# A change to a kernel

A Trainium2 kernel in raw Bass. Each change is traced through the code before it is run; then its result is given, and at the end why.

## The inputs

From the reference program:

~~~python
D_MODEL = 1024
BATCH = 1
SEQ = 512
DEPTH = 2
SSM_GROUP = 16
N_GROUPS = D_MODEL // SSM_GROUP
SSM_STATE = 64
N_HEADS = 16
HEAD_DIM = D_MODEL // N_HEADS
ATTN_DIM = N_HEADS * HEAD_DIM
D_FF = 4 * D_MODEL
Q_BLOCK = 128
N_A_LAYERS = DEPTH // 2
N_B_LAYERS = DEPTH - N_A_LAYERS
RMS_EPS = 1e-6
DT_MIN = 1e-3
DT_MAX = 1e-1
DEPTH_2 = 1
MEM_LEN = 256
DIFF_HEADS = 8
DIFF_HEAD_DIM = 64
DIFF_V_DIM = 2 * DIFF_HEAD_DIM
DIFF_QK_WIDTH = DIFF_HEADS * 2 * DIFF_HEAD_DIM
DIFF_WIDTH = DIFF_HEADS * DIFF_V_DIM
CONV_WIDTH = D_MODEL
CONV_K = 3
MEM_HEADS = 4
MEM_HEAD_DIM = 256
MEM_WIDTH = MEM_HEADS * MEM_HEAD_DIM
N_BRANCH = 3
D_FF_2 = 4 * D_MODEL
NORM_EPS = 1e-6
MASK_VALUE = -1e30
SPLIT_SIZES = (DIFF_QK_WIDTH, DIFF_QK_WIDTH, DIFF_WIDTH, 3 * CONV_WIDTH, MEM_WIDTH, N_BRANCH * D_MODEL)
SPLIT_POINTS = tuple(int(v) for v in np.cumsum(SPLIT_SIZES)[:-1])
PROJ_WIDTH = int(sum(SPLIT_SIZES))
_drawn_inputs = setup_inputs
def setup_inputs(seed=0):
    out = dict(first_inputs(seed))
    for name, value in second_inputs(seed + 1).items():
        if name != "x":
            out[name + "_2"] = value
    return out
def setup_inputs(seed=0):
    import zlib
    import numpy as np
    out = dict(_drawn_inputs(seed))
    spreads = {}
    factors = {'ssm_a_re': 64.0,
     'norm_mem_g_2': 8.0,
     'q_norm_g_2': 6.577,
     'k_norm_g_2': 6.163,
     'lam_k1_2': 2.997,
     'lam_q2_2': 24.141,
     'lam_k2_2': 64.0,
     'subln_g_2': 11.855,
     'mq_norm_g_2': 8.0,
     'mk_norm_g_2': 8.0,
     'norm_mlp_g_2': 3.802}
    for name, (base, spread) in spreads.items():
        noise = np.random.default_rng([zlib.crc32(name.encode()), seed]).standard_normal(out[name].shape)
        drawn = base * np.exp(spread * noise) if base else spread * noise
        out[name] = __import__('jax').numpy.asarray(drawn.astype(out[name].dtype))
    for name, factor in factors.items():
        out[name] = (out[name] * factor).astype(out[name].dtype)
    return out
~~~

## The kernel

This version passes the check below. Parts that the changes do not touch are left out, as marked.

~~~python
import math
from contextlib import ExitStack
import numpy as np
import concourse.bass as bass
from concourse import mybir
F32 = mybir.dt.float32
F32R = mybir.dt.float32r
ACT = mybir.ActivationFunctionType
ALU = mybir.AluOpType
AX = mybir.AxisListType
P = 128
D = 1024
L = 512
KC = D // P
# ... lines 15 to 17 left out
EPS = 1e-6
G = 64
GC = 16
NS = 64
CH = P // GC
NK = L // CH
GB = 8
BATCHES = G // GB
SB = 16
SI = NK // SB
ZP = 4
PARTS = [0, 2 * GB, 6 * GB, G]
# ... lines 30 to 33 left out
ML = 256
MB = ML // P
STAGES = [("glu", 16)]
# ... lines 37 to 44 left out
FIRST, COUNT, NSLAB = {}, dict(STAGES), 0
for _n, _c in STAGES:
    FIRST[_n] = NSLAB
    NSLAB += _c
RAW = 4
MEM_SLABS, MEM_PAIRS, MEM_ROWS = 16, 8, 4
VECS = ["mlp0", "mix1", "kv", "mlp1", "final", "mix_2", "memg", "mlp_2", "cw0", "cw1", "cw2", "bg0", "bg1", "bg2"]
COLS = ["bf", "qg", "kg", "sub", "mq0", "mq1", "mk0", "mk1", "sgn"]
# ... lines 53 to 55 left out
class Slab:
    def __init__(self, at, idx, it, body):
        self.at, self.idx, self.it, self.body = at, idx, it, body
    def done(self, d=0):
        n = self.at + d + 1
        return n if self.it is None else self.it * self.body + n
    def raw_full(self, d=0):
        n = 16 * ((self.at + d) // RAW + 1)
        return n if self.it is None else self.it * (16 * self.body // RAW) + n
    def chunk(self, per=1):
        n = self.idx // per
        return n if self.it is None else self.it * (self.body // per) + n
class Counts:
    def __init__(self):
        self.n, self.it, self.per = {}, None, {}
    def up(self, sem, by=1):
        self.n[sem] = self.n.get(sem, 0) + by
        return self.now(sem)
    def now(self, sem, d=0):
# ... lines 75 to 77 left out
    before = {s: cnt.n.get(s, 0) for s in per}
    with eng.Fori(0, times) as it:
        cnt.it, cnt.per = it, per
        yield it
        cnt.it, cnt.per = None, {}
# ... lines 83 to 85 left out
def slabs(eng, cnt, name, per, body=4, peel=0):
    first, count = FIRST[name], COUNT[name]
    if first + count == NSLAB:
        peel = count // body
    for s in range(min(peel * body, count)):
        yield Slab(first + s, s, None, 0)
    turns = count // body - peel
    if count % body or turns < 2:
        for s in range(peel * body, count):
            yield Slab(first + s, s, None, 0)
        return
    for it in loop(eng, cnt, turns, per):
        for s in range(body):
            yield Slab(first + peel * body + s, peel * body + s, it, body)
def two_blocks(nc, a):
    ctx = ExitStack()
    base = 16512
    KB = 1024
    def at(name, off, shape, dt=F32):
        return nc.alloc_sbuf_tensor_at(name, [P] + list(shape), dt, offset=base + off)
    R = at("resid", 0, [KC, L])
    raw = at("w_raw", 16 * KB, [RAW, D])
    WH = at("w_hi", 32 * KB, [2, D], F32R)
    WL = at("w_lo", 40 * KB, [2, D], F32R)
# ... lines 110 to 113 left out
    QH, QL = at("q_hi", P3 * KB, [KC, L], F32R), at("q_lo", (P3 + 16) * KB, [KC, L], F32R)
# ... lines 115 to 137 left out
    so = 48 * KB
    def ss(name, nbytes, shape, dt=F32):
        nonlocal so
        so += nbytes
        assert so <= 192 * KB, so
        return at(name, so - nbytes, shape, dt)
    U = ss("ssm_u", G * NK * 4, [G, NK])
    V = ss("ssm_v", G * NK * 4, [G, NK])
    S = ss("ssm_s", G * NK * 4, [G, NK])
    soS = so - G * NK * 4
    Bre, Bim = (at(n, soS + i * G * GC * 4, [G, GC]) for i, n in enumerate(("b_re", "b_im")))
    Cre, Cim, B0, DK = (at(n, i * G * GC * 4, [G, GC]) for i, n in enumerate(("c_re", "c_im", "b_0", "d_diag")))
    CL = ss("ssm_cl", G * CH * GC * 4, [G, CH, GC])
# ... lines 151 to 165 stand in the diff
    LR, LI = at("lam_re", soT, [CH + 1, G]), at("lam_im", soT + 2304, [CH + 1, G])
    LT = at("lam_t", soL, [4, G])
    ZB = at("z_b", P1 * KB, [KC, L])
    so = 192 * KB
# ... lines 170 to 178 left out
    T, T2, SQ, ACC, PSQ = (sm(n, [L]) for n in ("t", "t2", "sq", "acc", "psq"))
    VAL = at("val", (P2 + 28) * KB, [L])
    ident = sm("ident", [P])
# ... lines 182 to 185 left out
    VECT, COLT = sm("vecs", [len(VECS), KC]), sm("cols", [len(COLS)])
    vec = {n: VECT[:, i, :] for i, n in enumerate(VECS)}
# ... lines 188 to 194 left out
    MRB = at("mem_rms", (P2 + 26) * KB, [ML])
    MSQ = at("mem_sq", (P2 + 27) * KB, [ML])
    MT2, KACC = at("mem_t", P2 * KB, [ML]), at("mem_acc", (P2 + 1) * KB, [ML])
    KSQ = at("mem_k_sq", (P2 + 2) * KB, [2 * ML])
# ... lines 199 to 205 stand in the diff
        return ctx.enter_context(nc.psum_tensor(name, [P, 512], F32))
    with ctx:
        LIN = [pb("lin0"), pb("lin1")]
        SCP = ctx.enter_context(nc.psum_tensor("sc", [P, 2 * 512], F32))
        SC = [SCP[:, 0:512], SCP[:, 512:1024], pb("sc2")]
        CS = [SC[0][:, 0:P], SC[2][:, 0:2 * P], SC[0][:, P:L], SC[1][:]]
        BANKS = ((3,), (2, 0), (1,))
        TRP = ctx.enter_context(nc.psum_tensor("tr", [P, 2 * 512], F32))
        TR = [TRP[:, 0:512], TRP[:, 512:1024], pb("tr2")]
        AUX = TR[2]
        MS = [SC[qb // 2][:, qb % 2 * ML:(qb % 2 + 1) * ML] for qb in range(TB)]
        MO = (SC[2], TR[2])
        XTP, YTP = (LIN[i][:].rearrange("p (j g) -> p j g", j=CH) for i in range(2))
        TW = SCP[:].rearrange("p (g j c) -> p g j c", g=GB, j=CH)
        for i, n in enumerate("fr fi var rms".split()):
            SA[n] = SC[2][:, i * G:(i + 1) * G]
# ... lines 222 to 228 stand in the diff
        s_raw = [sem(f"raw_full{i}") for i in range(RAW)]
        s_hi, s_lo = sem("w_hi_done"), sem("w_lo_done")
        s_used, s_evac = sem("slab_used"), sem("slab_evac")
        s_x, s_hid = sem("x_ready"), sem("hid_ready")
        s_t, s_h = sem("t_ready"), sem("h_ready")
        s_step, s_astep, s_pstep = sem("dve_step"), sem("act_step"), sem("pool_step")
        s_in = [sem(f"in{i}") for i in range(7)]
        s_out = sem("out_written")
        s_ss, s_ms, s_v, s_rt = sem("sumsq_ready"), sem("meansq_ready"), sem("var_ready"), sem("root_ready")
        s_sig, s_sq, s_tp = sem("sig_ready"), sem("square_ready"), sem("transposed")
        s_const = sem("consts_ready")
        s_pad, s_rows, s_frow = sem("fox_padded"), sem("f_rows"), [sem(f"f_ready{par}") for par in range(2)]
        s_qk, s_vt = sem("fox_qk_ready"), sem("fox_v_ready")
        s_dup, s_fold, s_sum = sem("fox_copies"), sem("fox_folded"), sem("fox_summed")
        s_sc, s_mx, s_e, s_p = sem("scores_done"), sem("max_ready"), sem("exp_ready"), sem("probs_ready")
        s_ph, s_pl, s_o, s_oh = sem("probs_hi"), sem("probs_lo"), sem("attn_out"), sem("attn_hi")
# ... lines 245 to 253 stand in the diff
        s_cols, s_me, s_mex = sem("cols_in"), sem("mem_early_in"), sem("mem_scaled")
        s_mw = [sem(f"mem_w{i}") for i in range(RAW)]
        s_mu, s_mread, s_mst, s_kvr = sem("mem_slab_used"), sem("mem_pair_read"), sem("mem_stored"), sem("mem_kv_raw_in")
        s_keym, s_keyr, s_krt, s_kt, s_ksq, s_km, s_kroot, s_kn, s_khi, s_vhi, s_mkv = (sem(n) for n in (
            "key_means", "key_root", "key_rms_ready", "mem_k_scaled", "mem_k_squared", "mem_k_means", "mem_k_root",
            "mem_k_normed", "mem_k_hi", "mem_v_hi", "mem_kv_ready"))
        s_xq, s_xsum, s_xcomb = sem("x_squared"), sem("x_sums_ready"), sem("x_sums_combined")
        s_gfm, s_rnorm = sem("final_mix_ready"), sem("resid_normed")
        maskf = RB[:, 0:P]
        block = ctx.enter_context(nc.Block())
        def toeplitz_rows(eng, b, j):
            eng.dma_start(MT[j * GC:(j + 1) * GC, b % 2, :, :],
                          KP[0:GC, b % 2, :, j:j + CH, :].rearrange("p g j c -> p g (j c)")).then_inc(s_mt[b % 2], 16)
# ... lines 267 to 311 stand in the diff
                             a["z"][h * D // ZP:(h + 1) * D // ZP].rearrange("(n p) t -> p n t", p=P)).then_inc(s_zb[h], 16)
            for h in range(ZP):
# ... lines 314 to 323 stand in the diff
                        sp.wait_ge(s_lo, it * RAW + (s + 1 - RAW))
                        load(s, it * RAW + s, s_raw[s])
            def forget_rows(pair, par):
                h, f = 2 * pair + par, FROW[par]
                if pair:
                    sp.wait_ge(s_sc, 3 * (h - 1))
                else:
                    sp.wait_ge(s_pad, 1)
# ... lines 332 to 335 left out
            first, last = (qkv0 + 6) // RAW * RAW, -(-(qkv0 + 30) // RAW) * RAW
# ... lines 337 to 352 left out
        def _(pe):
            c = Counts()
            def linear(sl, xh, xl, cols=L, mid=None, ready=None, mid_at=3):
                b = (sl.at) % 2
                pe.wait_ge(s_lo, sl.done())
                if sl.at >= 2:
                    pe.wait_ge(s_evac, sl.done(-2))
                out = LIN[b][:, 0:cols]
                for k in range(KC):
                    if ready is not None:
                        pe.wait_ge(s_x, ready(k))
                    if k == mid_at and mid is not None:
                        mid()
                    w = slice(k * P, (k + 1) * P)
                    nc.tensor.matmul(out, WH[:, b, w], xh[:, k, 0:cols], start=(k == 0), stop=False)
                    nc.tensor.matmul(out, WH[:, b, w], xl[:, k, 0:cols], start=False, stop=False)
                    last = nc.tensor.matmul(out, WL[:, b, w], xh[:, k, 0:cols], start=False, stop=(k == KC - 1))
                last.then_inc(s_used, 1)
# ... lines 371 to 373 left out
            def chunks(n=KC, per=1):
                x0 = c.now(s_x)
                c.up(s_x, n)
                return lambda k: x0 + per * (k + 1)
            def stage(name, xh, xl, cols=L, ready=None, norm=False, mid=None, mid_at=3):
                first = ready is not None
                second = None
                for sl in slabs(pe, c, name, {}, peel=int(first)):
                    if second is not None:
                        linear(sl, xh, xl, cols, second, None, 2)
                    else:
                        linear(sl, xh, xl, cols, mid if first else None, ready if first else None, mid_at)
                    second = mean_square if first and norm else None
                    first = False
            mem_at = [0]
            def memory(n):
                for i in range(mem_at[0], mem_at[0] + n):
                    slab, k = divmod(i, KC)
                    pair, half = divmod(slab, 2)
                    bank = MB_OF[pair]
                    if k == 0:
                        pe.wait_ge(s_mw[slab % RAW], 16 * (slab // RAW + 1))
                        if half == 0 and bank in MB_OF[:pair]:
                            pe.wait_ge(s_mread, pair)
                    if slab < MEM_SLABS // 2:
                        last = nc.tensor.matmul(bank[:, half * ML:(half + 1) * ML], raw[:, slab % RAW, k * P:(k + 1) * P], ME[:, k, :],
                                                start=(k == 0), stop=(k == KC - 1))
                    else:
                        for j in range(2 * k, 2 * k + 2):
                            mb, ch = divmod(j, KC)
                            o = mb * ML + half * P
                            last = nc.tensor.matmul(bank[:, o:o + P], ME[:, ch, mb * P:(mb + 1) * P], raw[:, slab % RAW, ch * P:(ch + 1) * P],
                                                    start=(ch == 0), stop=(ch == KC - 1))
                    if k == KC - 1:
                        last.then_inc(s_mu, 1)
                mem_at[0] += n
            pe.wait_ge(s_const, 1)
            for h in range(2):
                pe.wait_ge(s_usq, h + 1)
                for b in range(h * BATCHES // 2, (h + 1) * BATCHES // 2):
                    last = nc.tensor.matmul(AUX[:], bo16, USQ[:, b * GB:(b + 1) * GB, :].rearrange("p g k -> p (g k)"),
# ... lines 415 to 432 stand in the diff
                if b:
                    pe.wait_ge(s_vr, b)
                for g in range(GB):
                    last = nc.tensor.matmul(IN[:, g * NK:(g + 1) * NK], WI[b % 2][:, g, :], U[:, b * GB + g, :],
                                            start=True, stop=True)
                last.then_inc(s_vk, 1)
            transposes(0)
            for b in range(1, BATCHES):
# ... lines 441 to 447 stand in the diff
                if b:
                    pe.wait_ge(s_kp, 2 * b)
                for g in range(GB):
                    at_g = b * GB + g
                    last = nc.tensor.matmul(SCP[0:GC, g * P:(g + 1) * P], B0[:, at_g, :],
                                            CL[:, at_g, :, :].rearrange("p j c -> p (j c)"), start=True, stop=True)
                last.then_inc(s_k, 1)
# ... lines 455 to 469 stand in the diff
                        pe.wait_ge(s_state, part)
                for g in range(GB):
                    at_g = b * GB + g
                    last = nc.tensor.matmul(WB[b][:, g * NK:(g + 1) * NK], CL[:, at_g, :, :].rearrange("p j c -> p (j c)"),
# ... lines 474 to 505 stand in the diff
                buf = [(AH, AL), (QH, QL)]
                for part in ("up0", "up1", "down0", "up2", "down1", "up3", "down2", "down3"):
                    q = int(part[-1])
                    if part[:-1] == "up":
                        stage(f"{name}.{part}", XH, XL, L, ready, True)
                        ready = None
# ... lines 512 to 516 left out
            def to_keys(name, xh, xl, cols=L, blocks=TB, first=None, behind=None):
# ... lines 518 to 523 left out
                for sl in slabs(pe, c, name, {s_x: 4}, peel=1):
                    def mid():
# ... lines 526 to 791 left out
        def _(act):
            c = Counts()
            def split_hi(sl):
                if sl.at + 2 >= NSLAB: return
                b, r = (sl.at + 2) % 2, (sl.at + 2) % RAW
                act.wait_ge(s_raw[r], sl.raw_full(2))
                if sl.at >= 0:
                    act.wait_ge(s_used, sl.done())
                nc.scalar.activation(WH[:, b, :], raw[:, r, :], ACT.Copy).then_inc(s_hi, 1)
# ... lines 801 to 804 left out
            def root(y, ms, per=D, ready=s_ms):
                act.wait_ge(ready, c.up(ready))
                i = PERS.index(per) if per else len(PERS)
                nc.scalar.activation(y, ms, ACT.Abs_reciprocal_sqrt, bias=epsc[:, i:i + 1]).then_inc(s_rt, 1)
                c.up(s_rt)
            def root_and_half_square(y, ms, t, per):
                root(y, ms, per)
                act.wait_ge(s_rt, c.now(s_rt))
# ... lines 813 to 828 stand in the diff
            act.wait_ge(s_in[6], 16)
# ... lines 830 to 863 stand in the diff
                    act.wait_ge(s_vk, b - 1)
                for j in range(2):
                    nc.scalar.activation(WI[b % 2][:, 4 * j:4 * j + 4, :].rearrange("p g n -> p (g n)"), TR[j][:], ACT.Copy).then_inc(s_wi, 1)
            def inflow_read(b):
                act.wait_ge(s_vk, b + 1)
                nc.scalar.activation(V[:, b * GB:(b + 1) * GB, :].rearrange("p g k -> p (g k)"), IN[:], ACT.Copy).then_inc(s_vr, 1)
            inflow_weights(0)
# ... lines 871 to 877 stand in the diff
                if b >= 2:
                    act.wait_ge(s_mt[b % 2], 16 * CH * (b // 2))
                for j in range(2):
                    nc.scalar.activation(KP[0:GC, b % 2, 4 * j:4 * j + 4, CH - 1:, :].rearrange("p g j c -> p g (j c)"),
# ... lines 882 to 899 stand in the diff
            def z_split(h):
# ... lines 901 to 914 stand in the diff
                return t[:, bass.ds(n, 1), :].rearrange("p a t -> p (a t)") if not isinstance(n, int) else t[:, n, :]
            def gain(name, n):
                v = vec[name]
# ... lines 918 to 1067 left out
            for h in range(DH):
# ... lines 1069 to 1082 left out
                nc.scalar.activation(T[:], TR[0][:], ACT.Copy).then_inc(s_oh, 1)
                nc.scalar.activation(SQ[:], TR[0][:], ACT.Square).then_inc(s_sq, 1)
                root_and_half_square(ACC[:], AUX[:], T2[:], 2 * HD)
            dif_out(DH - 1)
            def memory_in(i):
# ... lines 1088 to 1093 stand in the diff
                if i == 2:
                    for h in range(MH):
                        act.dma_start(VR[:, :, 2 * h * P:2 * (h + 1) * P],
                                      a["kv"][MH + h].rearrange("p (b d) -> p b d", b=MB)).then_inc(s_kvr, 16)
# ... lines 1098 to 1165 left out
        def _(dve):
            c = Counts()
            TT, STT, TS = nc.vector.tensor_tensor, nc.vector.scalar_tensor_tensor, nc.vector.tensor_scalar
            def after(ins):
                ins.then_inc(s_step, 1)
                dve.wait_ge(s_step, c.up(s_step))
# ... lines 1172 to 1224 left out
            A_ = SA
# ... lines 1226 to 1239 left out
            for n in (1, 2, 4):
# ... lines 1241 to 1245 left out
                after(TT(dr, ar, lr, ALU.mult))
                after(TT(t, ai, li, ALU.mult))
                after(TT(dr, dr, t, ALU.subtract))
                after(TT(di, ar, li, ALU.mult))
# ... lines 1250 to 1286 stand in the diff
            W_, W_SI = (SA["wr"], SA["wi"]), (SA["w_si_r"], SA["w_si_i"])
            r, i = W_
            for _ in range(SI.bit_length() - 1):
                TT(SA["t0"], r, r, ALU.mult)
                TT(SA["t1"], i, i, ALU.mult)
                after(STT(out=SA["s1"], in0=r, scalar=2.0, in1=i, op0=ALU.mult, op1=ALU.mult))
# ... lines 1293 to 1299 stand in the diff
                c.up(s_step)
                TT(t2[bot], w[1][top], s[top], ALU.mult).then_inc(s_step, 1)
                c.up(s_step)
                after(TT(t1, w[0], s, ALU.mult))
                after(TT(t3, t1, v, ALU.add))
                after(TT(out, t3, t2, ALU.add))
            def in_block(t, i, g=slice(0, G)):
# ... lines 1307 to 1318 stand in the diff
                    cmul_add(in_block(S, i + 1, g), wide(W_, g), in_block(S, i, g), in_block(V, i, g), ST1[:, g], ST2[:, g], ST3[:, g])
                dve.sem_inc(s_state, 1)
            dve.wait_ge(s_yk, BATCHES)
            split_lo(Slab(-2, 0, None, 0))
# ... lines 1323 to 1343 left out
            def mlp(name, next_gain):
                hid = ((AH, AL), (QH, QL))
                for part in ("up0", "up1", "down0", "up2", "down1", "up3", "down2", "down3"):
# ... lines 1347 to 1349 left out
                    for sl in slabs(dve, c, f"{name}.{part}", {s_t: 4, s_h: 4, s_hid: 4} if up else {s_h: 4 * len(next_gain), s_x: 4 * len(next_gain)} if last else {}, peel=int(part == "up0")):
                        dve.wait_ge(s_used, sl.done())
                        n = sl.chunk()
                        if up:
                            first = part == "up0" and sl.idx == 0
# ... lines 1355 to 1726 left out
        def _(pool):
            c = Counts()
            g_ = nc.gpsimd
# ... lines 1730 to 1735 stand in the diff
            after(g_.memset(epsc[:, len(PERS):], EPS * EPS))
            after(g_.memset(bo64[:], 0.0))
            after(g_.memset(bo16, 0.0))
# ... lines 1739 to 1749 left out
            after(g_.memset(bo16, 1.0 / D))
            after(g_.affine_select(out=b16, in_=b16, compare_op=ALU.is_ge, fill=0.0, base=0,
                                   pattern=[[-GC, CH], [0, GC]], channel_multiplier=1))
# ... lines 1753 to 1765 stand in the diff
                def chan(t):
                    return t[:, b * GB:(b + 1) * GB, :].unsqueeze(2).to_broadcast([P, GB, CH, GC])
                clb = CL[:, b * GB:(b + 1) * GB, :, :]
# ... lines 1769 to 1780 stand in the diff
                else:
                    after(g_.tensor_tensor(sq[:, 0:cols], src, src, ALU.mult))
                    after(g_.tensor_tensor(ACC[:, 0:cols], ACC[:, 0:cols], sq[:, 0:cols], ALU.add))
# ... lines 1784 to 1786 left out
            pool.sem_inc(s_ss, 1)
# ... lines 1788 to 1811 left out
def kernel(**inputs):
# ... lines 1813 to 1819 left out
        return np.stack(parts, axis=1).reshape(-1, P, D)
    def mlp(w1, w2):
        up, down = cols(w1), [cols(w2[q * D:(q + 1) * D]) for q in range(QUARTERS)]
        ups = [up[q * KC:(q + 1) * KC] for q in range(QUARTERS)]
        return [ups[0], ups[1], down[0], ups[2], down[1], ups[3], down[2], down[3]]
    glu = cols(x["ssm_w_glu"][0])
# ... lines 1826 to 1829 left out
    part = [win[i * KC:(i + 1) * KC] for i in range(10)]
# ... lines 1831 to 1842 left out
    vecs = dict(mlp0=x["mlp_norm"][0], mix1=x["mix_norm"][1], kv=x["kv_norm"], mlp1=x["mlp_norm"][1],
# ... lines 1844 to 1857 left out
        return np.concatenate([v, v], axis=0)
    g0 = np.tile(x["mix_norm"][0].reshape(G, GC).T, (CH, 1))
    skip = np.zeros((P, G), np.float32)
    skip[0:GC] = x["ssm_d"][0].reshape(G, GC).T
    logdt = np.broadcast_to(x["ssm_log_dt"][0][None, :], (P, G))
    ssm_s = np.concatenate([logdt, twice(x["ssm_a_re"][0]), twice(x["ssm_a_im"][0]), g0, skip], axis=1)
    xs = x["x"][0]
    x_a = xs.reshape(SB, SI, CH, G, GC)[:, :, ::-1].transpose(2, 4, 3, 1, 0).reshape(P, G, NK)
# ... lines 1866 to 1871 stand in the diff
        lamv=np.broadcast_to(lamv[None, :], (P, 4 * HD)),
        mem=x["mem_2"][0].T.reshape(KC, P, ML).transpose(1, 0, 2))
    arrays = {n: np.ascontiguousarray(v) for n, v in arrays.items()}
    aps = {n: nc.dram_tensor(n, v.shape, F32, kind="ExternalInput").ap() for n, v in arrays.items()}
    aps["z"] = nc.dram_tensor("z_scratch", (D, L), F32, kind="Internal").ap()
    aps["kv"] = nc.dram_tensor("kv_scratch", (MEM_PAIRS, P, 2 * ML), F32, kind="Internal").ap()
    aps["out"] = nc.dram_tensor("out", (P, KC, L), F32, kind="ExternalOutput").ap()
# ... lines 1879 to 1881 left out
~~~

## The check

Each version is built for the chip and then run in the instruction-level simulator with its race detector on. The run must end, and the outputs must be finite and agree with the reference within bounds. A version can fail by a data race, a semaphore race, a deadlock, NaN or inf, wrong values, a read of memory that it has not written, or a refusal by the build. The simulator fills memory that was never written with NaN and refuses most reads of bytes that still belong to an earlier tile.

## Change 1, to the kernel above

~~~diff
--- before.py
+++ after.py
@@ -151,15 +151,19 @@
     Y = ss("ssm_y", G * NK * 4, [G, NK])
     USQ = at("ssm_usq", so - 3 * G * NK * 4, [G, NK])
     ME, MST = at("mem_early", so - 8 * KB, [KC, ML]), at("mem_stage", so - 16 * KB, [MEM_ROWS, 2 * ML])
-    WT = at("ssm_wt", 32 * KB, [GB, CH, GC])
+    WT = [at("ssm_wt0", 32 * KB, [GB, CH, GC])]
     WI = [at("ssm_wi0", 36 * KB, [GB, P]), at("ssm_wi1", 44 * KB, [GB, P])]
     MT = at("ssm_mt", 40 * KB, [2, GB, P])
     KP = ss("ssm_kp", 2 * GB * (2 * CH - 1) * GC * 4, [2, GB, 2 * CH - 1, GC])
     BBr, BBi = ss("bb_re", G * GC * 4, [G, GC]), ss("bb_im", G * GC * 4, [G, GC])
+    WT.append(ss("ssm_wt1", GB * CH * GC * 4, [GB, CH, GC]))
+    GR = at("gain_row", so, [G, GC])
     SE, ST1 = at("scan_e", 32 * KB, [G, SB]), at("scan_1", 36 * KB, [G, SB])
     ST2, ST3 = ss("scan_2", G * SB * 4, [G, SB]), ss("scan_3", G * SB * 4, [G, SB])
     XT, YT = ss("pow_x", CH * G * 4, [CH, G]), ss("pow_y", CH * G * 4, [CH, G])
     TC = ss("tmp_c", GB * CH * GC * 4, [GB, CH, GC])
+    MST2 = at("mem_stage2", so - GB * CH * GC * 4, [2, 2 * ML])
+    mem_stage = [MST[:, p % MEM_ROWS, :] for p in range(MEM_PAIRS - 2)] + [MST2[:, p, :] for p in range(2)]
     soT = so
     soL = so - GB * CH * GC * 4 - 2 * CH * G * 4
     assert soT + 4608 <= 192 * KB, soT
@@ -199,7 +203,7 @@
     KEYR, KEYT = at("key_rms", (P2 + 28) * KB, [MB]), at("key_t", (P2 + 28) * KB + 32, [MB])
     SA = {}
     for tile, names in ((T2, "logdt are aim gain skip dt er zr"), (SQ, "th ph sin cos n den"),
-                        (ACC, "t0 t1 wr wi s1 s2 s3 num"), (T, "w_si_r w_si_i rms_a root")):
+                        (ACC, "t0 t1 wr wi s1 s2 s3 num"), (T, "w_si_r w_si_i skip_g rms_a root")):
         for i, n in enumerate(names.split()):
             SA[n] = tile[:, i * G:(i + 1) * G]
     def pb(name):
@@ -222,7 +226,7 @@
         TBA = SCP[:].rearrange("p (g c) -> p g c", c=GC)
         IN = SC[2]
         KEYM = TR[1][:, 0:MB * HD].rearrange("p (b c) -> p b c", b=MB)[:, :, 0]
-        MB_OF = [TR[0], TR[1], TR[0], TR[2], TR[2], SC[2], TR[2], SC[1]]
+        MB_OF = [TR[0], TR[1], TR[2], TR[2], SC[2], TR[2], SC[0], TR[0]]
         WB = (LIN[0], LIN[1], TR[0], TR[1], SC[2], TR[2], SC[0], SC[1])
         def sem(name):
             return ctx.enter_context(nc.semaphore(name))
@@ -245,9 +249,9 @@
         s_tab, s_b0, s_cl, s_wt, s_wtt, s_wi = (sem(n) for n in ("tables_ready", "b0_ready", "cl_ready", "wt_ready", "wt_transposed", "wi_ready"))
         s_k, s_kp, s_vk, s_vr, s_yk = (sem(n) for n in ("kernels_done", "kp_ready", "inflow_done", "inflow_read", "within_done"))
         s_mt = [sem(f"mt_full{i}") for i in range(2)]
-        s_u, s_usq, s_usum, s_ug = (sem(n) for n in ("u_ready", "u_squares", "u_sum", "u_gain"))
+        s_u, s_usq, s_usum = (sem(n) for n in ("u_ready", "u_squares", "u_sum"))
         s_pow, s_xt, s_kd = (sem(n) for n in ("powers_ready", "power_tables", "kp_d_added"))
-        s_mid, s_state, s_y2, s_z = (sem(n) for n in ("block_states_ready", "states_ready", "y2_done", "z_ready"))
+        s_state, s_y2, s_z = (sem(n) for n in ("states_ready", "y2_done", "z_ready"))
         s_zd, s_zb = ([sem(f"{n}{i}") for i in range(ZP)] for n in ("z_dram", "zb_full"))
         s_mg = sem("merged_ready")
         s_memin = sem("mem_in")
@@ -267,45 +271,49 @@
         def z_store(eng, h, j):
             g = slice(h * G // ZP, (h + 1) * G // ZP)
             eng.dma_start(a["z"][h * D // ZP:(h + 1) * D // ZP, j * NK:(j + 1) * NK].rearrange("(g c) k -> c g k", c=GC),
-                          Y[j * GC:(j + 1) * GC, g, :]).then_inc(s_zd[h], 16)
+                          (Y if h < ZP // 2 else V)[j * GC:(j + 1) * GC, g, :]).then_inc(s_zd[h], 16)
         @block.sync
         def _(sp):
             def load(slot, slab, full):
                 sp.dma_start(raw[:, slot, :], a["w"][bass.ds(slab, 1), :, :].rearrange("a p n -> (a p) n")).then_inc(full, 16)
+            sp.dma_start(COLT[:], a["cols"]).then_inc(s_cols, 16)
             sp.wait_ge(s_in[0], 16)
+            for dst, name in ((Bre, "b_re"), (Bim, "b_im")):
+                sp.dma_start(dst[:], a[name]).then_inc(s_in[5], 16)
             sp.dma_start(U[:], a["x_a"]).then_inc(s_in[6], 16)
+            sp.dma_start(VECT[:], a["vecs"]).then_inc(s_in[2], 16)
+            sp.dma_start(GR[:], a["gain_r"]).then_inc(s_in[5], 16)
             sp.dma_start(ME[:], a["mem"]).then_inc(s_me, 16)
-            sp.wait_ge(s_in[5], 32)
+            sp.wait_ge(s_in[5], 48)
             def mem_load(i):
                 if i >= RAW:
                     sp.wait_ge(s_mu, i - RAW + 1)
                 sp.dma_start(raw[:, i % RAW, :], a["w_mem"][i]).then_inc(s_mw[i % RAW], 16)
             def mem_store(p):
                 sp.wait_ge(s_mread, p + 1)
-                sp.dma_start(a["kv"][p], MST[:, p % MEM_ROWS, :]).then_inc(s_mst, 16)
+                sp.dma_start(a["kv"][p], mem_stage[p]).then_inc(s_mst, 16)
             def weights(s):
                 sp.wait_ge(s_mu, MEM_SLABS - RAW + s + 1)
                 load(s, s, s_raw[s])
             for i in range(RAW):
                 mem_load(i)
-            for p in range(MEM_PAIRS - 3):
+            def mem_next(p):
                 for i in range(2):
                     mem_load(RAW + 2 * p + i)
                 mem_store(p)
+            for p in range(3):
+                mem_next(p)
             for b in range(BATCHES):
-                if b == 4:
-                    for i in range(2):
-                        mem_load(MEM_SLABS - 2 + i)
-                    mem_store(MEM_PAIRS - 3)
+                if b in (2, 5, 7):
+                    mem_next((b + 4) // 2)
                 sp.wait_ge(s_kd, b + 1)
                 if b >= 2:
                     sp.wait_ge(s_yk, b - 1)
                 for j in range(CH):
                     toeplitz_rows(sp, b, j)
-            for p in range(2):
-                mem_store(MEM_PAIRS - 2 + p)
-                for i in range(2):
-                    weights(2 * p + i)
+            mem_store(MEM_PAIRS - 2)
+            for i in range(2):
+                weights(i)
             def z_load(h):
                 sp.wait_ge(s_zd[h], 16 * CH)
                 sp.dma_start(ZB[:, h * KC // ZP:(h + 1) * KC // ZP, :],
@@ -314,10 +322,13 @@
                 sp.wait_ge(s_z, (h + 1) * BATCHES // ZP)
                 for j in range(CH // 2 + (h == ZP - 1)):
                     z_store(sp, h, j)
-                if 1 <= h < ZP - 1:
+                if h:
                     z_load(h - 1)
-            for h in range(ZP - 2, ZP):
-                z_load(h)
+            weights(2)
+            z_load(ZP - 1)
+            sp.dma_start(R[:], a["x_b"]).then_inc(s_in[1], 16)
+            weights(3)
+            mem_store(MEM_PAIRS - 1)
             def loads(first, last):
                 with sp.Fori(first // RAW, last // RAW) as it:
                     for s in range(RAW):
@@ -415,18 +426,18 @@
                                             start=(b == 0), stop=(b == BATCHES - 1))
             last.then_inc(s_usum, 1)
             pe.wait_ge(s_mex, KC)
-            memory(48)
+            memory(32)
             pe.wait_ge(s_v, 3)
-            memory(16)
+            memory(2)
             pe.wait_ge(s_u, 1)
             def transposes(b):
                 pe.wait_ge(s_wt, b + 1)
                 if b == 0:
-                    pe.wait_ge(s_mread, 3)
+                    pe.wait_ge(s_mread, 2)
                 if b:
                     pe.wait_ge(s_wi, 2 * b)
                 for g in range(GB):
-                    last = nc.tensor.transpose(TRP[:, g * P:(g + 1) * P], WT[:, g, :, :].rearrange("p j c -> p (j c)"), ident[:])
+                    last = nc.tensor.transpose(TRP[:, g * P:(g + 1) * P], WT[b % 2][:, g, :, :].rearrange("p j c -> p (j c)"), ident[:])
                 last.then_inc(s_wtt, 1)
             def inflow(b):
                 pe.wait_ge(s_wi, 2 * (b + 1))
@@ -441,7 +452,6 @@
                 transposes(b)
                 memory(2)
                 inflow(b - 1)
-            memory(2)
             inflow(BATCHES - 1)
             def kernels(b):
                 pe.wait_ge(s_cl, b + 1)
@@ -455,15 +465,12 @@
             def within(b):
                 pe.wait_ge(s_mt[b % 2], 16 * CH * (b // 2 + 1))
                 if WB[b] in MB_OF:
-                    pe.wait_ge(s_mread, max(p for p in range(MEM_PAIRS) if MB_OF[p] is WB[b]) + 1)
+                    pe.wait_ge(s_mread, max(p for p in range(MEM_PAIRS - 1) if MB_OF[p] is WB[b]) + 1)
                 for g in range(GB):
                     last = nc.tensor.matmul(WB[b][:, g * NK:(g + 1) * NK], MT[:, b % 2, g, :], U[:, b * GB + g, :],
                                             start=(g == 0), stop=False)
                 last.then_inc(s_yk, 1)
             pe.wait_ge(s_b0, 2)
-            def keep_clock(bank, n):
-                for _ in range(n):
-                    nc.tensor.matmul(bank[:], ident[:], U[:, 0:GB, :].rearrange("p g k -> p (g k)"), start=True, stop=True)
             def outflow(b):
                 for part in range(1, len(PARTS)):
                     if b * GB == PARTS[part - 1]:
@@ -474,32 +481,42 @@
                                             S[:, at_g, :], start=False, stop=(g == GB - 1))
                 last.then_inc(s_y2, 1)
             kernels(0)
+            pe.wait_ge(s_vr, BATCHES)
+            memory(4)
             kernels(1)
-            pe.wait_ge(s_vr, BATCHES)
-            memory(8)
-            for b, n in enumerate((4, 4, 5, 5, 6, 0)):
+            for b, n in enumerate((12, 6, 6, 6, 6, 8)):
                 kernels(b + 2)
                 memory(n)
+                if b + 2 == BATCHES - 1:
+                    pe.wait_ge(s_kp, 2 * BATCHES)
+                    memory(4)
                 within(b)
-            pe.wait_ge(s_kp, 2 * BATCHES)
-            memory(6)
-            pe.wait_ge(s_mid, 1)
-            memory(10)
+            memory(12)
             for b in range(2):
                 outflow(b)
+            within(7)
             within(6)
-            pe.wait_ge(s_mread, MEM_PAIRS)
-            keep_clock(WB[7], 4)
-            for b in range(2, 6):
+            for b in range(2, BATCHES):
                 outflow(b)
-            keep_clock(WB[7], 1)
-            within(7)
-            for b in range(6, BATCHES):
-                outflow(b)
-            def glu_wait():
-                pe.wait_ge(s_z, 2)
-                keep_clock(LIN[1], 6)
-            stage("glu", QH, QL, ready=chunks(), mid=glu_wait, mid_at=4)
+            z_ready = chunks()
+            def glu_part(sl, chunks_of):
+                pe.wait_ge(s_lo, sl.done())
+                for k in chunks_of:
+                    pe.wait_ge(s_x, z_ready(k))
+                    w = slice(k * P, (k + 1) * P)
+                    nc.tensor.matmul(LIN[sl.idx][:], WH[:, sl.idx, w], QH[:, k, :], start=(k == 0), stop=False)
+                    nc.tensor.matmul(LIN[sl.idx][:], WH[:, sl.idx, w], QL[:, k, :], start=False, stop=False)
+                    last = nc.tensor.matmul(LIN[sl.idx][:], WL[:, sl.idx, w], QH[:, k, :], start=False, stop=(k == KC - 1))
+                if chunks_of[-1] == KC - 1:
+                    last.then_inc(s_used, 1)
+            pe.wait_ge(s_z, 3)
+            memory(16)
+            for part in (range(0, KC - 2), range(KC - 2, KC)):
+                for i in range(2):
+                    glu_part(Slab(FIRST["glu"] + i, i, None, 0), part)
+            for sl in slabs(pe, c, "glu", {}, peel=1):
+                if sl.idx >= 2 or sl.it is not None:
+                    linear(sl, QH, QL)
             def mlp(name):
                 ready = chunks()
                 hid0 = c.now(s_hid)
@@ -813,16 +830,12 @@
                 nc.scalar.activation(t, y, ACT.Square, scale=0.5 ** 0.5).then_inc(s_rt, 1)
                 c.up(s_rt)
             act.dma_start(T2[:, 0:5 * G], a["ssm_s"]).then_inc(s_in[0], 16)
-            act.dma_start(COLT[:], a["cols"]).then_inc(s_cols, 16)
-            for dst, name in ((Bre, "b_re"), (Bim, "b_im")):
-                act.dma_start(dst[:], a[name]).then_inc(s_in[5], 16)
-            act.dma_start(VECT[:], a["vecs"]).then_inc(s_in[2], 16)
-            for dst, name in ((Cre, "c_re"), (Cim, "c_im")):
-                act.dma_start(dst[:], a[name]).then_inc(s_in[4], 16)
             act.wait_ge(s_in[0], 16)
             nc.scalar.activation(SA["dt"], SA["logdt"], ACT.Exp).then_inc(s_astep, 1)
             act.wait_ge(s_v, c.up(s_v))
             nc.scalar.activation(SA["er"], SA["zr"], ACT.Exp).then_inc(s_astep, 1)
+            for dst, name in ((Cre, "c_re"), (Cim, "c_im")):
+                act.dma_start(dst[:], a[name]).then_inc(s_in[4], 16)
             act.wait_ge(s_v, c.up(s_v))
             nc.scalar.activation(SA["sin"], SA["th"], ACT.Sin).then_inc(s_astep, 1)
             nc.scalar.activation(SA["cos"], SA["ph"], ACT.Sin).then_inc(s_astep, 1)
@@ -830,34 +843,35 @@
             for h in range(2):
                 g = slice(h * G // 2, (h + 1) * G // 2)
                 nc.scalar.activation(USQ[:, g, :], U[:, g, :], ACT.Square).then_inc(s_usq, 1)
-            act.wait_ge(s_in[2], 16)
-            act.wait_ge(s_me, 16)
-            for k in range(KC):
-                nc.scalar.activation(ME[:, k, :], ME[:, k, :], ACT.Copy, scale=vec["memg"][:, k:k + 1]).then_inc(s_mex, 1)
             def mem_read(p):
                 act.wait_ge(s_mu, 2 * (p + 1))
-                if p >= MEM_ROWS:
+                if MEM_ROWS <= p < MEM_PAIRS - 2:
                     act.wait_ge(s_mst, 16 * (p - MEM_ROWS + 1))
-                nc.scalar.activation(MST[:, p % MEM_ROWS, :], MB_OF[p][:], ACT.Copy).then_inc(s_mread, 1)
+                if p == MEM_PAIRS - 2:
+                    act.wait_ge(s_cl, BATCHES)
+                nc.scalar.activation(mem_stage[p], MB_OF[p][:], ACT.Copy).then_inc(s_mread, 1)
             top, bot = slice(0, NS), slice(NS, P)
             act.wait_ge(s_pow, 1)
             for first, x, y in ((0, XT, YT), (1, XTP, YTP)):
+                if first:
+                    act.wait_ge(s_in[2], 16)
+                    act.wait_ge(s_me, 16)
+                    for k in range(KC):
+                        nc.scalar.activation(ME[:, k, :], ME[:, k, :], ACT.Copy, scale=vec["memg"][:, k:k + 1]).then_inc(s_mex, 1)
                 j = slice(first, first + CH)
                 nc.scalar.activation(x[top], LR[top, j, :], ACT.Copy).then_inc(s_xt, 1)
                 nc.scalar.activation(x[bot], LI[bot, j, :], ACT.Copy).then_inc(s_xt, 1)
                 nc.scalar.activation(y[top], LI[top, j, :], ACT.Copy, scale=-1.0).then_inc(s_xt, 1)
                 nc.scalar.activation(y[bot], LR[bot, j, :], ACT.Copy).then_inc(s_xt, 1)
-            mem_read(0)
             root(SA["rms_a"], SA["var"], D, s_v)
             act.wait_ge(s_rt, c.now(s_rt))
             nc.scalar.activation(SA["rms"], SA["rms_a"], ACT.Copy).then_inc(s_rt, 1)
             c.up(s_rt)
-            mem_read(1)
+            mem_read(0)
             act.wait_ge(s_tab, 1)
             for half, src in ((slice(0, NS), BBr), (slice(NS, P), BBi)):
                 nc.scalar.activation(B0[half], src[half], ACT.Copy).then_inc(s_b0, 1)
-            mem_read(2)
-            mem_read(3)
+            mem_read(1)
             def inflow_weights(b):
                 act.wait_ge(s_wtt, b + 1)
                 if b >= 2:
@@ -871,7 +885,7 @@
             for b in range(1, BATCHES):
                 inflow_weights(b)
                 inflow_read(b - 1)
-            mem_read(4)
+            mem_read(2)
             inflow_read(BATCHES - 1)
             def kernels(b):
                 act.wait_ge(s_k, b + 1)
@@ -882,18 +896,13 @@
                                          SC[j][0:GC, :].rearrange("p (g n) -> p g n", g=4), ACT.Copy).then_inc(s_kp, 1)
             for b in range(BATCHES):
                 kernels(b)
-                if b in (3, 6):
-                    mem_read(5 + b // 6)
-            act.wait_ge(s_kd, BATCHES)
-            for i in range(2):
-                act.wait_ge(s_mt[i], 16 * CH * BATCHES // 2)
-            act.dma_start(R[:], a["x_b"]).then_inc(s_in[1], 16)
-            mem_read(MEM_PAIRS - 1)
-            act.wait_ge(s_mst, 16 * MEM_PAIRS)
+                if b in (2, 5, 7):
+                    mem_read((b + 4) // 2)
+            mem_read(6)
             def gelus(h):
                 for b in range(h * BATCHES // ZP, (h + 1) * BATCHES // ZP):
                     act.wait_ge(s_y2, b + 1)
-                    nc.scalar.activation(Y[:, b * GB:(b + 1) * GB, :].rearrange("p g k -> p (g k)"), WB[b][:], ACT.Gelu_apprx_tanh).then_inc(s_z, 1)
+                    nc.scalar.activation((Y if h < ZP // 2 else V)[:, b * GB:(b + 1) * GB, :].rearrange("p g k -> p (g k)"), WB[b][:], ACT.Gelu_apprx_tanh).then_inc(s_z, 1)
                 act.wait_ge(s_z, (h + 1) * BATCHES // ZP)
                 for j in range(CH // 2 + (h == ZP - 1), CH):
                     z_store(act, h, j)
@@ -901,14 +910,15 @@
                 act.wait_ge(s_zb[h], 16)
                 for k in range(h * KC // ZP, (h + 1) * KC // ZP):
                     hi(QH[:, k, :], ZB[:, k, :])
-            for h in range(ZP - 1):
+            act.wait_ge(s_mst, 16 * (MEM_PAIRS - 1))
+            for h in range(ZP):
                 gelus(h)
+            act.wait_ge(s_state, len(PARTS) - 1)
+            split_hi(Slab(-2, 0, None, 0))
             z_split(0)
             z_split(1)
-            act.wait_ge(s_state, len(PARTS) - 1)
-            split_hi(Slab(-2, 0, None, 0))
-            gelus(ZP - 1)
             split_hi(Slab(-1, 0, None, 0))
+            mem_read(MEM_PAIRS - 1)
             z_split(2)
             z_split(3)
             def row(t, n):
@@ -1088,6 +1098,7 @@
                 if i == 0:
                     act.wait_ge(s_evac, FIRST["conv"] + COUNT["conv"])
                     act.wait_ge(s_o, c.now(s_o))
+                    act.wait_ge(s_mst, 16 * MEM_PAIRS)
                     act.dma_start(MX[:], a["mem"]).then_inc(s_memin, 16)
                     for h in range(MH):
                         act.dma_start(KR[:, 2 * h:2 * h + 2, :].rearrange("p j m -> p (j m)"), a["kv"][h]).then_inc(s_kvr, 16)
@@ -1250,37 +1261,6 @@
                 after(TT(t, ai, lr, ALU.mult))
                 after(TT(di, di, t, ALU.add))
             dve.sem_inc(s_pow, 1)
-            dve.wait_ge(s_in[5], 32)
-            fr, fi = (A_[n].unsqueeze(2).to_broadcast([P, G, GC]) for n in ("fr", "fi"))
-            for out, f0, f1, op in ((BBr, fr, fi, ALU.subtract), (BBi, fi, fr, ALU.add)):
-                TT(TBA, Bre[:], f0, ALU.mult).then_inc(s_step, 1)
-                TT(out[:], Bim[:], f1, ALU.mult).then_inc(s_step, 1)
-                dve.wait_ge(s_step, c.up(s_step, 2))
-                after(TT(out[:], TBA, out[:], op))
-            dve.sem_inc(s_tab, 1)
-            dve.wait_ge(s_usum, 1)
-            nc.vector.tensor_reduce(SA["var"], AUX[:].rearrange("p (g k) -> p k g", k=NK), axis=AX.X, op=ALU.add).then_inc(s_v, 1)
-            dve.wait_ge(s_rt, c.up(s_rt, 2))
-            after(STT(out=SA["root"], in0=SA["rms_a"], scalar=-0.5, in1=SA["rms"], op0=ALU.mult, op1=ALU.mult))
-            after(STT(out=SA["root"], in0=SA["var"], scalar=EPS, in1=SA["root"], op0=ALU.add, op1=ALU.mult))
-            after(STT(out=SA["rms"], in0=SA["root"], scalar=1.5, in1=SA["rms"], op0=ALU.add, op1=ALU.mult))
-            dve.wait_ge(s_ug, 1)
-            TT(U[:], U[:], SA["rms"].unsqueeze(1).to_broadcast([P, G, NK]), ALU.mult).then_inc(s_u, 1)
-            dve.wait_ge(s_xt, 8)
-            for b in range(BATCHES):
-                g = slice(b * GB, (b + 1) * GB)
-                def tab(t):
-                    return t[:, :, g].rearrange("p j g -> p g j").unsqueeze(3).to_broadcast([P, GB, CH, GC])
-                def chan(t):
-                    return t[:, g, :].unsqueeze(2).to_broadcast([P, GB, CH, GC])
-                if b:
-                    dve.wait_ge(s_wt, b)
-                TT(TW, chan(BBi), tab(YTP), ALU.mult).then_inc(s_step, 1)
-                if b:
-                    dve.wait_ge(s_wtt, b)
-                TT(WT[:], chan(BBr), tab(XTP), ALU.mult).then_inc(s_step, 1)
-                dve.wait_ge(s_step, c.up(s_step, 2))
-                TT(WT[:], WT[:], TW, ALU.add).then_inc(s_wt, 1)
             nc.vector.tensor_copy(SA["wr"], LR[:, CH, :])
             nc.vector.tensor_copy(SA["wi"][bot], LI[bot, CH, :])
             after(TS(SA["wi"][top], LI[top, CH, :], -1.0, None, ALU.mult))
@@ -1293,7 +1273,38 @@
                 TT(W_SI[0], SA["t0"], SA["t1"], ALU.subtract)
                 after(nc.vector.tensor_copy(W_SI[1], SA["s1"]))
                 r, i = W_SI
-            dve.wait_ge(s_vr, BATCHES)
+            dve.wait_ge(s_in[5], 48)
+            fr, fi = (A_[n].unsqueeze(2).to_broadcast([P, G, GC]) for n in ("fr", "fi"))
+            for out, f0, f1, op in ((BBr, fr, fi, ALU.subtract), (BBi, fi, fr, ALU.add)):
+                TT(TBA, Bre[:], f0, ALU.mult).then_inc(s_step, 1)
+                TT(out[:], Bim[:], f1, ALU.mult).then_inc(s_step, 1)
+                dve.wait_ge(s_step, c.up(s_step, 2))
+                after(TT(TBA, TBA, out[:], op))
+                after(TT(out[:], TBA, GR[:], ALU.mult))
+            dve.sem_inc(s_tab, 1)
+            dve.wait_ge(s_usum, 1)
+            nc.vector.tensor_reduce(SA["var"], AUX[:].rearrange("p (g k) -> p k g", k=NK), axis=AX.X, op=ALU.add).then_inc(s_v, 1)
+            dve.wait_ge(s_rt, c.up(s_rt, 2))
+            after(STT(out=SA["root"], in0=SA["rms_a"], scalar=-0.5, in1=SA["rms"], op0=ALU.mult, op1=ALU.mult))
+            after(STT(out=SA["root"], in0=SA["var"], scalar=EPS, in1=SA["root"], op0=ALU.add, op1=ALU.mult))
+            after(STT(out=SA["rms"], in0=SA["root"], scalar=1.5, in1=SA["rms"], op0=ALU.add, op1=ALU.mult))
+            TT(U[:], U[:], SA["rms"].unsqueeze(1).to_broadcast([P, G, NK]), ALU.mult).then_inc(s_u, 1)
+            dve.wait_ge(s_xt, 8)
+            for b in range(BATCHES):
+                g = slice(b * GB, (b + 1) * GB)
+                def tab(t):
+                    return t[:, :, g].rearrange("p j g -> p g j").unsqueeze(3).to_broadcast([P, GB, CH, GC])
+                def chan(t):
+                    return t[:, g, :].unsqueeze(2).to_broadcast([P, GB, CH, GC])
+                if b:
+                    dve.wait_ge(s_wt, b)
+                TT(TW, chan(BBi), tab(YTP), ALU.mult).then_inc(s_step, 1)
+                if b >= 2:
+                    dve.wait_ge(s_wtt, b - 1)
+                wt = WT[b % 2][:]
+                TT(wt, chan(BBr), tab(XTP), ALU.mult).then_inc(s_step, 1)
+                dve.wait_ge(s_step, c.up(s_step, 2))
+                TT(wt, wt, TW, ALU.add).then_inc(s_wt, 1)
             nc.vector.memset(S[:, :, 0:1], 0.0)
             def cmul_add(out, w, s, v, t1, t2, t3):
                 TT(t2[top], w[1][bot], s[bot], ALU.mult).then_inc(s_step, 1)
@@ -1307,12 +1318,15 @@
                 return t[:, g, i * SB:(i + 1) * SB]
             def wide(w, g=slice(0, G)):
                 return [x[:, g].unsqueeze(2).to_broadcast([P, g.stop - g.start, SB]) for x in w]
-            for i in range(1, SI):
-                cmul_add(SE[:], wide(W_), in_block(V, 0) if i == 1 else SE[:], in_block(V, i), ST1[:], ST2[:], ST3[:])
+            dve.wait_ge(s_wtt, BATCHES - 1)
+            for half in range(2):
+                g = slice(half * G // 2, (half + 1) * G // 2)
+                dve.wait_ge(s_vr, (half + 1) * BATCHES // 2)
+                for i in range(1, SI):
+                    cmul_add(SE[:, g], wide(W_, g), in_block(V, 0, g) if i == 1 else SE[:, g], in_block(V, i, g), BBr[:, g], ST2[:, g], ST3[:, g])
             after(nc.vector.tensor_copy(S[:, :, 1], SE[:, :, 0]))
             for b in range(1, SB - 1):
                 cmul_add(S[:, :, b + 1], W_SI, S[:, :, b], SE[:, :, b], SA["s1"], SA["s2"], SA["s3"])
-            dve.sem_inc(s_mid, 1)
             for first, last in zip(PARTS, PARTS[1:]):
                 g = slice(first, last)
                 for i in range(SI - 1):
@@ -1730,6 +1744,7 @@
             def after(ins):
                 ins.then_inc(s_pstep, 1)
                 pool.wait_ge(s_pstep, c.up(s_pstep))
+            after(g_.memset(KP[0:GC, :, :, :, :], 0.0))
             after(g_.memset(onesd[:], 1.0 / D))
             for i, per in enumerate(PERS):
                 after(g_.memset(epsc[:, i:i + 1], EPS * per / D))
@@ -1753,13 +1768,22 @@
             after(g_.affine_select(out=b16, in_=b16, compare_op=ALU.is_ge, fill=0.0, base=GC - 1,
                                    pattern=[[GC, CH], [0, GC]], channel_multiplier=-1))
             pool.sem_inc(s_const, 1)
-            after(g_.memset(KP[0:GC, :, :, :, :], 0.0))
-            pool.wait_ge(s_usq, 2)
-            g_.tensor_tensor(U[:], U[:], SA["gain"].unsqueeze(2).to_broadcast([P, G, NK]), ALU.mult).then_inc(s_ug, 1)
+            pool.wait_ge(s_in[0], 16)
+            pool.wait_ge(s_xt, 2)
+            after(g_.tensor_tensor(SA["skip_g"][0:GC], SA["skip"][0:GC], SA["gain"][0:GC], ALU.mult))
+            after(g_.tensor_tensor(DK[0:GC], SA["skip_g"][0:GC].unsqueeze(2).to_broadcast([GC, G, GC]),
+                                   ident[0:GC, 0:GC].unsqueeze(1).to_broadcast([GC, G, GC]), ALU.mult))
+            def lag_zero(b):
+                pool.wait_ge(s_kp, 2 * (b + 1))
+                lag0 = KP[0:GC, b % 2, :, CH - 1, :]
+                g_.tensor_tensor(lag0, lag0, DK[0:GC, b * GB:(b + 1) * GB, :], ALU.add).then_inc(s_kd, 1)
             pool.wait_ge(s_in[4], 32)
             pool.wait_ge(s_usum, 1)
             pool.wait_ge(s_xt, 4)
             for b in range(BATCHES):
+                if b == BATCHES - 1:
+                    lag_zero(0)
+                    lag_zero(1)
                 def tab(t):
                     return (t[:, :, b * GB:(b + 1) * GB].rearrange("p j g -> p g j").unsqueeze(3)
                             .to_broadcast([P, GB, CH, GC]))
@@ -1769,12 +1793,8 @@
                 after(g_.tensor_tensor(clb, chan(Cre), tab(XT), ALU.mult))
                 after(g_.tensor_tensor(TC[:], chan(Cim), tab(YT), ALU.mult))
                 g_.tensor_tensor(clb, clb, TC[:], ALU.add).then_inc(s_cl, 1)
-            after(g_.tensor_tensor(DK[0:GC], SA["skip"][0:GC].unsqueeze(2).to_broadcast([GC, G, GC]),
-                                   ident[0:GC, 0:GC].unsqueeze(1).to_broadcast([GC, G, GC]), ALU.mult))
-            for b in range(BATCHES):
-                pool.wait_ge(s_kp, 2 * (b + 1))
-                lag0 = KP[0:GC, b % 2, :, CH - 1, :]
-                g_.tensor_tensor(lag0, lag0, DK[0:GC, b * GB:(b + 1) * GB, :], ALU.add).then_inc(s_kd, 1)
+            for b in range(2, BATCHES):
+                lag_zero(b)
             def square_sum(src, n, cols=L, sq=PSQ):
                 if isinstance(n, int) and n == 0:
                     after(g_.tensor_tensor(ACC[:, 0:cols], src, src, ALU.mult))
@@ -1866,6 +1886,7 @@
     lamv = np.concatenate([x[n][0] for n in ("lam_q1_2", "lam_k1_2", "lam_q2_2", "lam_k2_2")])
     arrays = dict(
         w=w, w_mem=cols(x["w_mem_kv_2"][0]), x_a=x_a, x_b=xs.T.reshape(KC, P, L).transpose(1, 0, 2), ssm_s=ssm_s,
+        gain_r=np.broadcast_to(x["mix_norm"][0].reshape(1, G, GC), (P, G, GC)),
         b_re=twice(x["ssm_b_re"][0]), b_im=twice(x["ssm_b_im"][0]),
         c_re=twice(x["ssm_c_re"][0].transpose(0, 2, 1)), c_im=twice(x["ssm_c_im"][0].transpose(0, 2, 1)),
         vecs=np.stack([feat(vecs[n]) for n in VECS], axis=1), cols=np.stack([colsd[n] for n in COLS], axis=1),
~~~

### Trace

1. The hunks, in order.
- Layout: `WT` becomes two buffers (`ssm_wt0` at 32 KB, `ssm_wt1` from `ss`). New are `GR` at `so`, `MST2` over `TC`, and `mem_stage`.
- `SA` gains `skip_g`; `rms_a` and `root` move up a slot in `T`.
- `MB_OF` gets new banks; `s_ug` and `s_mid` go.
- `z_store` reads `V` for h = 2, 3.
- SP takes the `COLT`, `Bre`, `Bim`, `VECT`, `GR` and `R` loads and reorders the memory loads, stores and weights.
- PE: new `memory` counts, `keep_clock` removed, `within(7)` before `within(6)`, new `glu_part`.
- ACT: reads, `ME` scaling, gelus and splits reordered; the `R` load and its waits removed.
- DVE: `W_SI` earlier, gain folded into `BBr`/`BBi`, `WT` alternated, block scan in halves with `BBr` as scratch.
- Pool: `KP` memset first, `DK` earlier, `lag_zero(0)` and `lag_zero(1)` before the last `CL` batch.
- Host: `gain_r`.

2. Space, in KB above 48. U, V, S take 16 each (96), CL 32 (128), Y 16 (144), KP 15 (159), BBr and BBi 4 each (167), WT1 4 (171), ST2 and ST3 (179), XT and YT 2 each (183), TC 4 (187). In bytes 191488 + 4608 = 196096 ≤ 196608, so the assert holds.

3. Aliases. `Bre` and `Bim` sit on S at 80-88. `USQ` is 96-112 on CL. `ME` is 136-144 and `MST` 128-136, both on Y; Y groups 0-31 are MST and groups 32-63 are ME. `GR` (171-175) is ST2. `MST2` is TC. `Cre`, `Cim`, `B0`, `DK` occupy 0-16, which is R. WT0 is SE (32-36), WI0 is ST1 (36-40), MT is 40-48, so its slot 1 is WI1. `WH` is 32-40, `WL` 40-48.

4. PE memory counts. 32 + 2 + 7×2 = 48 before `kernels(0)`; +4 = 52; +12, 6, 6, 6, 6, 8 = 64, 70, 76, 82, 88, 96; +4 = 100; +12 = 112; +16 = 128 = 16 × 8. Pair p ends at 16(p+1).

5. Banks by pair.
- Pair 0 (TR0) and 1 (TR1) are read before `transposes(0)`, which waits `s_mread >= 2`.
- Pair 2 (TR2 = AUX) starts after `pe.wait_ge(s_v, 3)`, the third increment being the reduce of AUX.
- Pair 3 (TR2) waits `s_mread >= 3`. Pair 4 (SC2 = IN) follows `s_vr >= 8`. Pair 5 (TR2) waits 5.
- Pair 6 (SC0) starts after `s_kp >= 16`. Pair 7 (TR0 = WB[2]) follows `s_z >= 3`, the gelu of batch 2.
- `within`: b=2 waits 1, b=3 waits 2, b=4 waits 5, b=5 waits 6, b=6 waits 7; b=7 (SC1) is not in `MB_OF` and follows `s_kp >= 16`.

6. Is there a cycle? ACT reads pairs 3, 4, 5 after `kernels` 2, 5, 7. PE has finished them at 64, 80, 96, each before it needs the next copy. SP before b=0 loads slabs up to 9 (needs `s_mu >= 6`, reached at 48) and stores pairs 0-2. At b=2 slab 11 needs `s_mu >= 8` (64, before `within(0)`). At b=5 slab 13 needs 10 (80, after `kernels(5)`), and PE first uses slab 12 at 96. At b=7 slab 15 needs 12 and `mem_store(5)` needs read 5; `within(7)` comes later. ACT `kernels(b)` needs MT rows of b-2, which SP issues after `s_yk >= b-3`, already given. Pool `lag_zero(1)` needs `kernels(1)`, which needs only `s_cl >= 2`. `weights(2)` needs `s_mu >= 15`, from `memory(16)` after `s_z >= 3`, with slabs 14, 15 loaded. No cycle appears.

7. Shared DMA semaphores. The Trainium skill, "DMA: Bandwidth & Descriptors", warns that partial counts of DMAs in flight on one semaphore mix. `s_in[5]` is now waited only at 48, its total; the printed waiters are SP and DVE.

8. `s_mst` thresholds. Read 4 waits 16 and read 5 waits 32, while stores 0, 1, 2 are issued with no wait on `s_mst` between them. Can store 1 or 2 fill the 16? Store 0 follows slab 5 (`s_mu >= 2`), store 2 follows read 2; nothing makes SP observe store 0 complete. The old code had the same waits with stores 0-3 ahead, but that alone does not close it. The risk stays; in time store 0 likely lands before store 1 is issued. The wait `16 * (MEM_PAIRS - 1)` = 112 is the total of stores 0-6, because store 7 needs read 7, later on ACT.

9. Y, V and MST2. Gelus 0-3 write over MST after `s_mst >= 112`. Gelus 4-7 write V groups 32-63, sparing ME for pair 7. DVE's last reads of those groups precede `s_state` 2 and 3, which `outflow(2)` and `outflow(6)` wait for before `s_y2`. Read 6 into TC waits `s_cl >= 8`.

10. The R load without its waits. It follows `s_z >= 8` on SP. That implies all `outflow`, all `within`, hence all Toeplitz rows (`s_mt` at 128), `s_kd >= 8` (SP's own wait) and every reader of B0, Cre, Cim and DK. Closed.

11. SE over WT0. WT0 serves b = 0, 2, 4, 6; `dve.wait_ge(s_wtt, BATCHES - 1)` is 7, transposes 0-6 done. WT reuse at b waits `s_wtt >= b-1`, transposes of b-2.

12. `BBr` as t1 in the block scan. Readers of BBr: DVE's WT loop and ACT's B0 copy. DVE waits `s_vr >= 4`, raised by ACT activations issued after the copy; "PSUM — Partial Sum Buffer" gives ScalarE a strict FIFO queue. ST1 (WI0) is first written after half 1's `s_vr >= 8`. GR is last read before `s_tab`, ahead of the ST2 writes, behind `after`.

13. `memset(S[:, :, 0:1])` over Bre/Bim follows the DVE reads closed by `s_step`. The last WT add has no step wait, but it touches WT1 and TW only. TW (SC0, SC1) against `kernels(0)`: PE waited `s_wt >= 8` in `transposes(7)`.

14. MT slot 1 over WI1. SP waits `s_kd >= 2`, after `kernels(1)`, after `s_vr >= 8`. Slot 0 touches no WI.

15. `U` scaling without `s_ug`. The ACT squares precede `s_usum`, which DVE waits. Pool `skip_g` writes T after `s_in[0]` and `s_xt >= 2`; what T held earlier is in lines left out. LT at `soL` (179-180, XT) is handled as before by `s_pow`.

16. Values. U now lacks the gain; B̄ carries it per (g, c) through GR, reaching WT and B0, and the skip term carries it through `skip_g`. `gain[0:GC]` is the table [c, g]. The result is unchanged. `TT(TBA, TBA, out)` has one PSUM input, as "PSUM — Partial Sum Buffer" requires.

17. GLU. LIN0 and LIN1 are separate banks, so the interleaved groups keep their bits. They are WB[0], WB[1], free after `s_z >= 3`. WH slots (SE, ST1) follow `s_state >= 3`; `split_lo` follows `s_yk >= 8`. `s_used` rises in order 0, 1. `split_hi(-1)` needs `weights(1)`, issued early. In `slabs`, peel 1 yields idx 0-3, and 0, 1 are skipped. `z_split(2)` needs `z_load(2)`, issued before `weights(2)`. QH and ZB offsets against ME, MST2 and V depend on P1 and P3, in lines left out; ME now lives until `memory(16)` ends, alongside `z_load(0..1)` and `z_split(0..1)`.

18. Weighing. No certain fault is found. Possible ones are an overlap of ZB or QH with ME, MST2 or V, which cannot be formed, and the partial `s_mst` waits. The riskiest new access is the R load over B0 and DK, closed by `sp.wait_ge(s_z, ...)` at 8. The forecast is a pass.

Verdict before the run: it passes the check (chance of passing: 62 in 100).

### Result

The version passed the check. It also gave the right result on a Trainium2 chip.

## Why change 1 passed

A near version failed with a semaphore race:

~~~text
SemaphoreRace: SP (I-301) increments semaphore 189:mem_stored from 96 to 112 and is not ordered after Activation (I-9844)'s wait for it >= 96, which can be met by SP (I-289) (incremented it to 96) and also by this update: on hardware the wait may pass after either.
~~~

From that version to this one:

~~~diff
--- before.py
+++ after.py
@@ -493,7 +493,9 @@
                 within(b)
             memory(12)
+            for b in range(2):
+                outflow(b)
             within(7)
             within(6)
-            for b in range(BATCHES):
+            for b in range(2, BATCHES):
                 outflow(b)
             z_ready = chunks()
@@ -909,5 +911,5 @@
                 for k in range(h * KC // ZP, (h + 1) * KC // ZP):
                     hi(QH[:, k, :], ZB[:, k, :])
-            act.wait_ge(s_mst, 16 * (MEM_PAIRS - 2))
+            act.wait_ge(s_mst, 16 * (MEM_PAIRS - 1))
             for h in range(ZP):
                 gelus(h)
@@ -1304,5 +1306,4 @@
                 dve.wait_ge(s_step, c.up(s_step, 2))
                 TT(wt, wt, TW, ALU.add).then_inc(s_wt, 1)
-            dve.wait_ge(s_vr, BATCHES)
             nc.vector.memset(S[:, :, 0:1], 0.0)
             def cmul_add(out, w, s, v, t1, t2, t3):
@@ -1318,6 +1319,10 @@
             def wide(w, g=slice(0, G)):
                 return [x[:, g].unsqueeze(2).to_broadcast([P, g.stop - g.start, SB]) for x in w]
-            for i in range(1, SI):
-                cmul_add(SE[:], wide(W_), in_block(V, 0) if i == 1 else SE[:], in_block(V, i), ST1[:], ST2[:], ST3[:])
+            dve.wait_ge(s_wtt, BATCHES - 1)
+            for half in range(2):
+                g = slice(half * G // 2, (half + 1) * G // 2)
+                dve.wait_ge(s_vr, (half + 1) * BATCHES // 2)
+                for i in range(1, SI):
+                    cmul_add(SE[:, g], wide(W_, g), in_block(V, 0, g) if i == 1 else SE[:, g], in_block(V, i, g), BBr[:, g], ST2[:, g], ST3[:, g])
             after(nc.vector.tensor_copy(S[:, :, 1], SE[:, :, 0]))
             for b in range(1, SB - 1):
~~~

The place most open to a fault is the ACT wait before the gelus, which write `Y` over `MST`. The near version waited `16 * (MEM_PAIRS - 2)` = 96. Beyond its place in SP's queue, `mem_store(MEM_PAIRS - 2)` needs only `s_mread >= 7`, raised by `mem_read(6)` ahead of that wait, so it can be in flight together with store 5. I-289 is likely store 5, and I-301 (96 to 112) store 6.

The rule behind the message: a DMA increment that a wait did not count must be ordered after the wait or after the increments that the wait counted, unless another wait already implies that the needed DMA has completed. The Trainium skill, "DMA: Bandwidth & Descriptors", agrees: two DMAs in flight on one semaphore can fill each other's count.

`act.wait_ge(s_mst, 16 * (MEM_PAIRS - 1))` asks for 112, all of stores 0-6. Store 7 needs `s_mread >= 8`, raised by `mem_read(MEM_PAIRS - 1)` after the wait.

The waits at 16 and 32 in `mem_read` stay partial. The `MST` rows that they guard are likely protected by the preceding `s_mu` waits (10 and 12). These imply that slabs 9 and 11 landed, 128-partition loads that SP issued after stores 0 and 1. Within one ring a later packet's write comes after an earlier packet's read, so a store has read its row by then where its packets share the rings of the slab's. No message confirms this reason.

The trace in hindsight. Step 8 decided it: 112 is the total of stores 0-6, since store 7 needs the later read 7.

Step 10 is false in "`s_mt` at 128": `within(6)` and `within(7)` wait 16 × 8 × 4 = 512 on each semaphore. The conclusion on `R` stands.

Step 6 is false in "needs only `s_cl >= 2`": on PE, `kernels(1)` also waits `s_kp >= 2` and stands behind `pe.wait_ge(s_vr, BATCHES)` and `memory(4)`. None of these needs the last `CL` batch, so the finding of no cycle stands.

Step 8 left the waits at 16 and 32 on a timing argument and missed the `s_mu` waits before them. The checker did not flag them.

Steps 15 and 17 rested on left-out lines: the earlier contents of `T`, the handling of `LT`, and the offsets `P1` and `P3`. The simulator pass shows no overlap of `ZB` or `QH` with live data. One right chip result does not exclude a timing-dependent race.

To carry over. When DMA stores that share one semaphore are reordered, check each wait on it: the value is the total of every DMA that can be issued before the wait passes, or every increment it does not count is ordered after the wait or after the increments it counts, or another wait already implies that the needed DMA has completed.
